# Depthwise convolution in the non-final blocks: partial sums of six channel tiles held in two PSUM banks, with a new split of the taps over the projection and attention steps

A Trainium2 kernel in raw Bass, reviewed for correctness before it was run.

## The reference

~~~python
import math
import jax, jax.numpy as jnp
from jax import lax
import numpy as np
D_MODEL = 1024
BATCH = 1
SEQ = 2048
DEPTH = 1
DEC_BATCH = 1
DEC_SEQ = 32
PAST_LEN = 4096
CHUNK = 64
WINDOW = 128
WINDOW_CHUNKS = WINDOW // CHUNK
HEAD_DIM = 64
N_HEADS = D_MODEL // HEAD_DIM
N_KV_HEADS = max(1, N_HEADS // 8)
GROUP = N_HEADS // N_KV_HEADS
ATTN_WIDTH = N_HEADS * HEAD_DIM
KV_WIDTH = N_KV_HEADS * HEAD_DIM
CONV_CHANNELS = D_MODEL
CONV_WIDTH = 31
N_BRANCHES = 2
D_FF = ((8 * D_MODEL + 3 * 256 - 1) // (3 * 256)) * 256
N_BUCKETS = 32
MAX_DISTANCE = 128
EPS = 1e-6
NEG_INF = -1e30
IN_WIDTH = ATTN_WIDTH + 2 * KV_WIDTH + 2 * CONV_CHANNELS + N_BRANCHES * D_MODEL
kernel_name = "hybrid_swa_sink_conformer_conv_stream_step"
def rmsnorm(x, g):
    xf = x.astype(jnp.float32)
    y = xf * lax.rsqrt(jnp.mean(xf * xf, axis=-1, keepdims=True) + EPS)
    return (y * g.astype(jnp.float32)).astype(x.dtype)
def layernorm(x, g, b):
    xf = x.astype(jnp.float32)
    mu = jnp.mean(xf, axis=-1, keepdims=True)
    xc = xf - mu
    y = xc * lax.rsqrt(jnp.mean(xc * xc, axis=-1, keepdims=True) + EPS)
    return (y * g.astype(jnp.float32) + b.astype(jnp.float32)).astype(x.dtype)
def t5_bucket(rel):
    half = N_BUCKETS // 2
    max_exact = half // 2
    ret = jnp.where(rel > 0, half, 0)
    n = jnp.abs(rel)
    nf = jnp.maximum(n, 1).astype(jnp.float32)
    large = max_exact + (jnp.log(nf / max_exact) / math.log(MAX_DISTANCE / max_exact)
                         * (half - max_exact)).astype(jnp.int32)
    large = jnp.minimum(large, half - 1)
    return ret + jnp.where(n < max_exact, n, large)
def rel_bias(table, rel):
    b = table[t5_bucket(rel)].astype(jnp.float32)
    return jnp.transpose(b, (2, 0, 1)).reshape(N_KV_HEADS, GROUP, rel.shape[0], rel.shape[1])
def sink_attention(q, k, v, bias, valid, sink):
    scale = HEAD_DIM ** -0.5
    s = jnp.einsum('bcqkgd,bcjkd->bckgqj', q.astype(jnp.float32), k.astype(jnp.float32)) * scale + bias
    s = jnp.where(valid[None, :, None, None, None, :], s, NEG_INF)
    sk = sink.astype(jnp.float32).reshape(1, 1, N_KV_HEADS, GROUP, 1, 1)
    m = jnp.maximum(jnp.max(s, axis=-1, keepdims=True), sk)
    p = jnp.exp(s - m)
    denom = jnp.sum(p, axis=-1, keepdims=True) + jnp.exp(sk - m)
    o = jnp.einsum('bckgqj,bcjkd->bcqkgd', p / denom, v.astype(jnp.float32))
    return o.astype(q.dtype)
def split_projection(h, w_in):
    B, T = h.shape[0], h.shape[1]
    z = h @ w_in
    idx = [ATTN_WIDTH, ATTN_WIDTH + KV_WIDTH, ATTN_WIDTH + 2 * KV_WIDTH,
           ATTN_WIDTH + 2 * KV_WIDTH + CONV_CHANNELS, ATTN_WIDTH + 2 * KV_WIDTH + 2 * CONV_CHANNELS]
    q, k, v, u_a, u_b, gl = jnp.split(z, idx, axis=-1)
    q = q.reshape(B, T, N_KV_HEADS, GROUP, HEAD_DIM)
    k = k.reshape(B, T, N_KV_HEADS, HEAD_DIM)
    v = v.reshape(B, T, N_KV_HEADS, HEAD_DIM)
    u = u_a * jax.nn.sigmoid(u_b)
    g = jax.nn.sigmoid(gl).reshape(B, T, N_BRANCHES, D_MODEL)
    return q, k, v, u, g
def prompt_attention(q, k, v, table, sink):
    B, T = q.shape[0], q.shape[1]
    n_c = T // CHUNK
    pad = WINDOW_CHUNKS * CHUNK
    qb = q.reshape(B, n_c, CHUNK, N_KV_HEADS, GROUP, HEAD_DIM)
    def band(t):
        tp = jnp.pad(t, ((0, 0), (pad, 0), (0, 0), (0, 0)))
        tp = tp.reshape(B, n_c + WINDOW_CHUNKS, CHUNK, N_KV_HEADS, HEAD_DIM)
        return jnp.concatenate([tp[:, i:i + n_c] for i in range(WINDOW_CHUNKS + 1)], axis=2)
    J = (WINDOW_CHUNKS + 1) * CHUNK
    rel = jnp.arange(J)[None, :] - pad - jnp.arange(CHUNK)[:, None]
    key_pos = jnp.arange(n_c)[:, None] * CHUNK - pad + jnp.arange(J)[None, :]
    valid = key_pos >= 0
    o = sink_attention(qb, band(k), band(v), rel_bias(table, rel), valid, sink)
    return o.reshape(B, T, ATTN_WIDTH)
def sample_attention(q, k_all, v_all, table, sink):
    B, S = q.shape[0], q.shape[1]
    J = k_all.shape[1]
    rel = jnp.arange(J)[None, :] - WINDOW - jnp.arange(S)[:, None]
    valid = jnp.ones((1, J), dtype=bool)
    o = sink_attention(q[:, None], k_all[:, None], v_all[:, None], rel_bias(table, rel), valid, sink)
    return o.reshape(B, S, ATTN_WIDTH)
def conv_branch(u_hist, w_dw, b_dw, ln_g, ln_b, w_pw):
    rhs = w_dw.reshape(CONV_WIDTH, 1, CONV_CHANNELS).astype(u_hist.dtype)
    y = lax.conv_general_dilated(u_hist, rhs, window_strides=(1,), padding='VALID',
                                 dimension_numbers=('NWC', 'WIO', 'NWC'),
                                 feature_group_count=CONV_CHANNELS) + b_dw
    y = jax.nn.silu(layernorm(y, ln_g, ln_b))
    return y @ w_pw
def merge_and_ffn(x, attn, conv, g, w_out, g_post_mix, g_pre_ffn, w_ffn_gate, w_ffn_up, w_ffn_down, g_post_ffn):
    m = g[:, :, 0] * attn + g[:, :, 1] * conv
    x = x + rmsnorm(m @ w_out, g_post_mix)
    h = rmsnorm(x, g_pre_ffn)
    f = (jax.nn.silu(h @ w_ffn_gate) * (h @ w_ffn_up)) @ w_ffn_down
    return x + rmsnorm(f, g_post_ffn)
def setup_inputs(seed: int = 0) -> dict:
    key = jax.random.key(seed)
    ks = jax.random.split(key, 22)
    nrm = jax.random.normal
    f32 = jnp.float32
    return {
        "x_prompt": nrm(ks[0], (BATCH, SEQ, D_MODEL), f32),
        "x_sample": nrm(ks[1], (DEC_BATCH, DEC_SEQ, D_MODEL), f32),
        "cache_k": nrm(ks[2], (DEPTH, DEC_BATCH, WINDOW, N_KV_HEADS, HEAD_DIM), f32),
        "cache_v": nrm(ks[3], (DEPTH, DEC_BATCH, WINDOW, N_KV_HEADS, HEAD_DIM), f32),
        "state_conv": 0.5 * nrm(ks[4], (DEPTH, DEC_BATCH, CONV_WIDTH - 1, CONV_CHANNELS), f32),
        "rel_bias_table": 0.5 * nrm(ks[5], (N_BUCKETS, N_HEADS), f32),
        "attn_sink": 0.5 * nrm(ks[6], (DEPTH, N_HEADS), f32),
        "g_pre_mix": 1.0 + 0.1 * nrm(ks[7], (DEPTH, D_MODEL), f32),
        "w_in": nrm(ks[8], (DEPTH, D_MODEL, IN_WIDTH), f32) * D_MODEL ** -0.5,
        "w_dw": nrm(ks[9], (DEPTH, CONV_WIDTH, CONV_CHANNELS), f32) * CONV_WIDTH ** -0.5,
        "b_dw": 0.02 * nrm(ks[10], (DEPTH, CONV_CHANNELS), f32),
        "ln_g": 1.0 + 0.1 * nrm(ks[11], (DEPTH, CONV_CHANNELS), f32),
        "ln_b": 0.02 * nrm(ks[12], (DEPTH, CONV_CHANNELS), f32),
        "w_conv_out": nrm(ks[13], (DEPTH, CONV_CHANNELS, D_MODEL), f32) * CONV_CHANNELS ** -0.5,
        "w_out": nrm(ks[14], (DEPTH, D_MODEL, D_MODEL), f32) * D_MODEL ** -0.5,
        "g_post_mix": 1.0 + 0.1 * nrm(ks[15], (DEPTH, D_MODEL), f32),
        "g_pre_ffn": 1.0 + 0.1 * nrm(ks[16], (DEPTH, D_MODEL), f32),
        "w_ffn_gate": nrm(ks[17], (DEPTH, D_MODEL, D_FF), f32) * D_MODEL ** -0.5,
        "w_ffn_up": nrm(ks[18], (DEPTH, D_MODEL, D_FF), f32) * D_MODEL ** -0.5,
        "w_ffn_down": nrm(ks[19], (DEPTH, D_FF, D_MODEL), f32) * D_FF ** -0.5,
        "g_post_ffn": 1.0 + 0.1 * nrm(ks[20], (DEPTH, D_MODEL), f32),
    }
def reference(x_prompt, x_sample, cache_k, cache_v, state_conv, rel_bias_table, attn_sink,
              g_pre_mix, w_in, w_dw, b_dw, ln_g, ln_b, w_conv_out, w_out, g_post_mix,
              g_pre_ffn, w_ffn_gate, w_ffn_up, w_ffn_down, g_post_ffn):
    yp = x_prompt
    ys = x_sample
    kp_l, vp_l, cp_l, ks_l, vs_l, cs_l = [], [], [], [], [], []
    for l in range(DEPTH):
        h = rmsnorm(yp, g_pre_mix[l])
        q, k, v, u, g = split_projection(h, w_in[l])
        attn = prompt_attention(q, k, v, rel_bias_table, attn_sink[l])
        u_hist = jnp.pad(u, ((0, 0), (CONV_WIDTH - 1, 0), (0, 0)))
        conv = conv_branch(u_hist, w_dw[l], b_dw[l], ln_g[l], ln_b[l], w_conv_out[l])
        kp_l.append(k[:, -WINDOW:])
        vp_l.append(v[:, -WINDOW:])
        cp_l.append(u[:, -(CONV_WIDTH - 1):])
        yp = merge_and_ffn(yp, attn, conv, g, w_out[l], g_post_mix[l], g_pre_ffn[l],
                           w_ffn_gate[l], w_ffn_up[l], w_ffn_down[l], g_post_ffn[l])
        h = rmsnorm(ys, g_pre_mix[l])
        q, k, v, u, g = split_projection(h, w_in[l])
        k_all = jnp.concatenate([cache_k[l], k], axis=1)
        v_all = jnp.concatenate([cache_v[l], v], axis=1)
        attn = sample_attention(q, k_all, v_all, rel_bias_table, attn_sink[l])
        u_hist = jnp.concatenate([state_conv[l], u], axis=1)
        conv = conv_branch(u_hist, w_dw[l], b_dw[l], ln_g[l], ln_b[l], w_conv_out[l])
        ks_l.append(k_all[:, -WINDOW:])
        vs_l.append(v_all[:, -WINDOW:])
        cs_l.append(u_hist[:, -(CONV_WIDTH - 1):])
        ys = merge_and_ffn(ys, attn, conv, g, w_out[l], g_post_mix[l], g_pre_ffn[l],
                           w_ffn_gate[l], w_ffn_up[l], w_ffn_down[l], g_post_ffn[l])
    return (yp, ys, jnp.stack(kp_l), jnp.stack(vp_l), jnp.stack(cp_l),
            jnp.stack(ks_l), jnp.stack(vs_l), jnp.stack(cs_l))
_drawn_inputs = setup_inputs
def setup_inputs(seed=0):
    import zlib
    import numpy as np
    out = dict(_drawn_inputs(seed))
    spreads = {}
    factors = {'attn_sink': 8.0, 'ln_b': 3.53}
    for name, (base, spread) in spreads.items():
        noise = np.random.default_rng([zlib.crc32(name.encode()), seed]).standard_normal(out[name].shape)
        drawn = base * np.exp(spread * noise) if base else spread * noise
        out[name] = __import__('jax').numpy.asarray(drawn.astype(out[name].dtype))
    for name, factor in factors.items():
        out[name] = (out[name] * factor).astype(out[name].dtype)
    return out
~~~

## The kernel before

This version passed the check below.

Parts that the change does not touch are left out, as marked.

~~~python
from contextlib import ExitStack
import numpy as np
import concourse.bass as bass
from concourse import mybir
F32 = mybir.dt.float32
F32R = mybir.dt.float32r
ACT = mybir.ActivationFunctionType
ALU = mybir.AluOpType
P = 128
D = 1024
KT = D // P
HD = 64
NH = 16
FF = 2816
FT = FF // P
SEQ = 2048
S = 32
WIN = 128
TAPS = 31
HIST = TAPS - 1
T = 512
NB = SEQ // T
TX = T + S
UW = HIST + T + HIST + S
YW = UW - HIST
YS = T + HIST
WIN0 = TX - P
SR = P - S
NEG = -1e30
EPS = 1e-6
ND = 3 * P
KINDS = (["glu_b", "glu_a"] * KT + ["q"] * KT + ["k", "v"] + ["gate"] * 2 * KT + ["conv"] * KT
         + ["out"] * KT + ["ffn_gate", "ffn_up"] * FT + ["down"] * FT)
NS = len(KINDS)
S_Q = 2 * KT
S_K = S_Q + KT
S_A = S_K + 2
S_C = S_A + 2 * KT
S_W = S_C + KT
S_F = S_W + KT
S_D = S_F + 2 * FT
HALF_W = KT // 2
HALF_D = FT // 2
BY_ACT = ("glu_b", "q", "gate", "ffn_gate")
BY_DVE = ("glu_a", "k", "v", "conv", "ffn_up")
RAW = 3
UNITS = 4 * (T // P)
def build(nc, x_prompt, x_sample, w_stream, w_dw, gains, sink, table, onehot, ident, g_post,
# ... lines 49 to 51 left out
    with ctx:
# ... lines 53 to 130 left out
        PS = ctx.enter_context(nc.psum_tensor("PS", [P, 8, T], F32))
        toep_dram = nc.dram_tensor("toep_dram", [P, NH * ND], F32, kind="Internal").ap()
        def sem(name):
            return ctx.enter_context(nc.semaphore(name))
# ... lines 135 to 188 left out
        def post_tile(b, tt, second):
            return 8 * b + tiles(b) * second + tt
        U0 = [UNITS * b for b in range(NB)]
        def groups(b):
            return [(0, TX // 2, 0), (TX // 2, TX // 2, 1)] if ext(b) else [(0, T, 0)]
        def cols(b):
            return TX if ext(b) else T
        def zbank(b, s):
            if not ext(b):
                return s % 2
            return 0 if S_A <= s < S_C else 2 * (s % 2)
        def z(b, s):
            k = zbank(b, s)
# ... lines 202 to 216 left out
        def o_half(b, half, tt, second):
            if half == 0 and tt < 2 and stash_of(b, second) is not None:
                return stash_of(b, second)[rows(tt), tt, :]
            return PS[rows(tt), obank(b, half, tt), :]
        def pair(b, tt, second):
            if not second:
                k = 4 + 2 * (tt % 2)
                return k, k + 1
            if ext(b):
                k = 2 * (tt % 4)
                return k, k + 1
            return tt, tt + 4
        def split_step(b, s):
            g = G(b, s) + 1
            if s == S_F or (s == 0 and b):
                return None
            return g if g < NB * NS else None
        def s0_at(s, b):
            if ext(b):
                return None, None, None
            n, k = tiles(b + 1), s - S_D
            start = k // 2 if k % 2 == 0 and k // 2 < n else None
            trans = (k - 1) // 2 if k % 2 == 1 and (k - 1) // 2 < n else None
            out = (k - 2) // 2 if k >= 2 and k % 2 == 0 and (k - 2) // 2 < n else None
            return start, trans, out
        def post_order(b):
            n = tiles(b)
            if ext(b):
                first, lags, count = [(tt, None, None, None) for tt in range(n)], (2 * n, 0, 1, 2), n + 2
            else:
                first, lags, count = [], (0, 2, 3, 4), n + 4
            return first + [tuple(i - lag if 0 <= i - lag < n else None for lag in lags)
                            for i in range(count)]
        def up_out(eng, b, kp):
            eng.wait_ge(z_dve, by_dve(b, S_F + 2 * (2 * kp + 1) + 1))
        def s0_loads(b, tt):
            n = norm_tile(b, tt, 0)
            return sum(norm_tile(bb, t, 0) <= n and norm_tile(bb, t, 0) % 2 == n % 2
                       for bb in range(b + 1) for t in range(tiles(bb)))
        def conv_ops(s):
            return 7 if 4 <= s < S_A else 6 if S_A <= s < S_C else 0
        NCONV = KT * TAPS
        assert sum(conv_ops(s) for s in range(NS)) >= NCONV
        @block.sync
        def _(sp):
            def load_x(b, tt):
                n = norm_tile(b, tt, 0)
                if n >= 2:
                    sp.wait_ge(hlo_ok, n - 1)
                if tt == 4:
                    sp.dma_start(xs[n % 2][SR:P, :], x_sample).then_inc(xs_in[n % 2], 16)
                else:
                    r0 = b * T + tt * P
                    sp.dma_start(xs[n % 2][:], x_prompt[r0:r0 + P, :]).then_inc(xs_in[n % 2], 16)
            def load_weights(g):
                if g >= NB * NS:
                    return
                if g >= RAW:
                    sp.wait_ge(w_lo_ok, g - RAW + 1)
                sp.dma_start(w_raw[:, g % RAW, :], w_stream[g % NS]).then_inc(raw_in[g % RAW], 16)
            def bias_from(first, count, shift, dst):
                src = bass.AP(toep_dram.tensor, P - 1 + shift + first,
                              [[NH * ND - 1, P], [ND, NH], [1, count]])
                sp.dma_start(dst, src).then_inc(bias_in, 16)
            def store_y(b):
                m = post_tile(b, tiles(b) - 1, 1)
                sp.wait_ge(pn_ok, m + 1)
                sp.dma_start(y_prompt[b * T:(b + 1) * T, :].rearrange("(t p) d -> p t d", p=P),
                             x1[:, 0:4, :]).then_inc(y_out, 16)
                if ext(b):
                    sp.dma_start(y_sample, x1[SR:P, 4, :]).then_inc(y_out, 16)
            load_x(0, 0)
            for dst, src in ((ident_sb, ident), (gn, gains), (dw, w_dw), (sink_sb, sink),
                             (table_sb, table), (onehot_sb, onehot)):
                sp.dma_start(dst[:], src).then_inc(const_in, 16)
            sp.dma_start(ckv[:, 0, :], cache_k).then_inc(const_in, 16)
            sp.dma_start(ckv[:, 1, :], cache_v).then_inc(const_in, 16)
# ... lines 294 to 304 left out
            sp.dma_start(v_win_s[0:P - S, :], cache_v[S:P, :]).then_inc(win_out, 16)
            for b in range(NB):
                for s in range(NS):
                    load_weights(G(b, s) + RAW)
                    if s == 1 and b:
                        store_y(b - 1)
                    if s == 1 and ext(b):
                        sp.wait_ge(w_used, G(b, 0))
                        sp.dma_start(u[:, :, HIST + T:UW - S], state).then_inc(state_in, 16)
                    if b == 0 and s == S_A + 3:
                        sp.wait_ge(ttr_done, 16)
                        bias_from(0, P, 0, bias[:, :, 0:P])
                    if ext(b) and s == S_A + 2:
                        sp.wait_ge(win_ok, 4)
                        sp.dma_start(k_win_p, kwin[:, 0, :]).then_inc(win_out, 16)
                        sp.dma_start(v_win_p, kwin[:, 1, :]).then_inc(win_out, 16)
                        sp.dma_start(k_win_s[:, P - S:P], kwin_s[:, 0, 0:S]).then_inc(win_out, 16)
                        sp.dma_start(v_win_s[P - S:P, :], kwin_s[SR:P, 1, :]).then_inc(win_out, 16)
                    if ext(b) and s == S_C - 1:
                        sp.wait_ge(ttr_done, 4 * (U0[b] + 16))
                        bias_from(0, P, SR, bias[:, :, 0:P])
                    if s == S_C:
                        sp.wait_ge(pv_done, U0[b] + units(b))
                        sp.dma_start(gp[:], g_post).then_inc(gp_in, 16)
                    if s == S_W:
# ... lines 330 to 332 left out
                        if ext(b):
                            sp.dma_start(x1[SR:P, 4, :], x_sample).then_inc(x1_in, 16)
                            sp.wait_ge(u_saved, NB + 1)
                            sp.dma_start(conv_p, u_hist[:]).then_inc(win_out, 16)
                            sp.dma_start(conv_s, u_new[:]).then_inc(win_out, 16)
# ... lines 338 to 341 left out
            store_y(NB - 1)
            sp.wait_ge(y_out, 16 * (NB + 1))
            sp.wait_ge(win_out, 16 * 8)
        @block.gpsimd
        def _(pool):
            links = [0]
            def link(ins):
                links[0] += 1
                ins.then_inc(pool_chain, 1)
                pool.wait_ge(pool_chain, links[0])
            def split_lo(g):
# ... lines 353 to 392 left out
            for b in range(NB):
                for s in range(NS):
                    split_lo(split_step(b, s))
                    if S_A <= s < S_C:
                        i = s - S_A
                        for n in [i] if i < 15 else range(i, units(b)):
                            pool.wait_ge(rl_ok, U0[b] + n + 1)
                            nc.gpsimd.tensor_tensor(p[:], p[:], rl.unsqueeze(2).broadcast_to([P, 4, 2 * P]),
                                                    ALU.mult).then_inc(p_ok, 1)
                    if s == S_C:
                        pool.wait_ge(sig_ok, 2 * b + 1)
                        pool.wait_ge(o_out, (U0[b] + units(b)) // 2)
                        for t in range(KT):
                            nc.gpsimd.tensor_tensor(gates[:, t, 0:cols(b)], gates[:, t, 0:cols(b)],
                                                    q[:, t, 0:cols(b)], ALU.mult).then_inc(ga_ok, 1)
                    if s == S_F - 1:
                        for tt in range(tiles(b)):
# ... lines 410 to 423 left out
        def _(pe):
# ... lines 425 to 440 left out
            def feature_major(b, s, x_hi, x_lo, parts):
# ... lines 442 to 446 left out
                for k in range(KT):
                    if s == S_C:
                        pe.wait_ge(alo_ok, b * KT + k + 1)
                    hi, lo = (w[:, g % 2, k * P:(k + 1) * P] for w in (w_hi, w_lo))
# ... lines 451 to 494 left out
                    for k in range(KT):
                        hi, lo = h_hi[:, k, t0:t0 + P], h_lo[:, k, t0:t0 + P]
                        wk = [w[:, g % 2, k * P:(k + 1) * P] for w in (w_hi, w_lo)]
                        nc.tensor.matmul(out, hi, wk[0], start=k == 0, stop=False)
                        nc.tensor.matmul(out, hi, wk[1], start=False, stop=False)
                        last = nc.tensor.matmul(out, lo, wk[0], start=False, stop=k == KT - 1)
                last.then_inc(w_used, 1)
            def scores(b, n):
                tt, kv = n // 4, n % 2
                d = slice(HD * kv, HD * kv + HD)
                gu = U0[b] + n
                if kv == 0:
                    pe.wait_ge(qs_lo_ok, gu // 2 + 1)
                if gu:
                    pe.wait_ge(ttr_done, 4 * gu)
                for h in range(4):
                    out = PS[:, 2 + h // 2, (h % 2) * 2 * P:(h % 2 + 1) * 2 * P]
                    if tt < 4:
                        parts = [(out, k_hi[d, tt * P:tt * P + 2 * P], k_lo[d, tt * P:tt * P + 2 * P])]
                    else:
                        parts = [(out[:, 0:P], ck_hi[d, :], ck_lo[d, :]),
                                 (out[:, P:2 * P], k_hi[d, P + WIN0:P + TX], k_lo[d, P + WIN0:P + TX])]
                    for o, khi, klo in parts:
                        nc.tensor.matmul(o, qs_hi[d, h, :], khi, start=True, stop=False)
                        nc.tensor.matmul(o, qs_hi[d, h, :], klo, start=False, stop=False)
                        last = nc.tensor.matmul(o, qs_lo[d, h, :], khi, start=False, stop=True)
                last.then_inc(qk_done, 1)
            def transpose_probs(b, n):
                gu = U0[b] + n
                pe.wait_ge(p_ok, gu + 1)
                if gu:
                    pe.wait_ge(pt_lo_ok, gu)
                for kt in range(2):
                    for h in range(4):
                        last = nc.tensor.transpose(PS[:, 4 + kt, h * P:(h + 1) * P],
                                                   p[:, h, kt * P:(kt + 1) * P], ident_sb[:])
                last.then_inc(pt_done, 1)
            def times_values(b, n):
                tt, kv = n // 4, n % 2
                gu = U0[b] + n
                o = gu // 2
                pe.wait_ge(pt_lo_ok, gu + 1)
                if kv == 0 and o >= 2:
                    pe.wait_ge(o_out, o - 1)
                for kt in range(2):
                    vt = (6, 5)[kt] if tt == 4 else tt + kt
                    vh, vl = (v[:, vt, :, :].rearrange("p a d -> p (a d)")[:, kv * HD:kv * HD + P]
                              for v in (v_hi, v_lo))
                    out = PS[:, 6 + o % 2, :]
                    nc.tensor.matmul(out, vh, pt_hi[:, kt, :], start=kv == 0 and kt == 0, stop=False)
                    nc.tensor.matmul(out, vh, pt_lo[:, kt, :], start=False, stop=False)
                    last = nc.tensor.matmul(out, vl, pt_hi[:, kt, :], start=False,
                                            stop=kv == 1 and kt == 1)
                last.then_inc(pv_done, 1)
            def channel_means(b, ypieces):
                pe.wait_ge(conv_step, (b + 1) * NCONV)
                pe.wait_ge(pt_lo_ok, U0[b] + units(b))
                pe.wait_ge(o_out, (U0[b] + units(b)) // 2)
                for k in range(KT):
                    for c0, n, off in ypieces:
                        last = nc.tensor.matmul(PS[:, 4 + off, 0:n], ones[:], y[:, k, c0:c0 + n],
# ... lines 556 to 569 left out
            pe.wait_ge(toep_sb, 1)
            for b in range(NB):
                ypieces = [(0, T, 0)] + ([(YS, S, 1)] if ext(b) else [])
                for s in range(NS):
                    if s == 0:
                        pe.wait_ge(hlo_ok, norm_tile(b, tiles(b) - 1, 0) + 1)
                    if s == 0 and b:
                        pe.wait_ge(stash_ok, stashes(b - 1, 1))
                    if s == 1 and ext(b):
                        pe.wait_ge(pn_ok, post_tile(b - 1, 3, 1) + 1)
                    if s < S_A - 1:
                        feature_major(b, s, h_hi, h_lo, groups(b))
                    elif s == S_A - 1:
                        values_of(b, s)
                    elif s < S_C:
                        i = s - S_A
                        if i == 0:
                            result_out(pe, b, S_A - 1)
                            result_out(pe, b, S_A - 2)
                            if b:
                                pe.wait_ge(pn_ok, post_tile(b - 1, tiles(b - 1) - 1, 1) + 1)
# ... lines 591 to 640 left out
        def _(act):
            A = nc.scalar.activation
# ... lines 643 to 649 left out
            def sum_squares(b, tt, second):
# ... lines 651 to 665 left out
                else:
                    k = pair(b, tt, 0)[0]
                    squares = PS[r, k:k + 2, :]
                A(squares, src.rearrange("p (a n) -> p a n", a=2), ACT.Square, accum_out=ssq[r, n % 4:n % 4 + 1]).then_inc(ss_ok, 1)
            def normed_hi(b, tt, second):
                n = norm_tile(b, tt, second)
# ... lines 672 to 707 left out
            def output(b, n):
# ... lines 709 to 712 left out
                src = PS[:, 6 + gu // 2 % 2, :].rearrange("p (h t) -> p h t", h=4)
                A(q[:, 4 * hh:4 * hh + 4, t0:t0 + P - r0], src[:, :, r0:P], ACT.Copy).then_inc(o_out, 1)
            def probs_hi(b, n):
                gu = U0[b] + n
# ... lines 717 to 742 left out
            for b in range(NB):
# ... lines 744 to 746 left out
                for s in range(NS):
# ... lines 748 to 769 left out
                    if kind == "gate":
                        A(over(b, gates[:, r - S_A, 0:c]), z(b, r), ACT.Copy).then_inc(z_act, 1)
                    if kind == "ffn_gate":
                        if r - S_F >= 4:
# ... lines 774 to 790 left out
                    if s == S_C:
                        if not ext(b):
                            for kx in (k_hi, k_lo):
                                A(kx[:, 0:P], kx[:, T:T + P].bitcast(F32), ACT.Copy)
                            for vx in (v_hi, v_lo):
                                ins = A(vx[:, 0, 0:3:2, :], vx[:, 4, 0:3:2, :].bitcast(F32), ACT.Copy)
                            ins.then_inc(hist_ok, 1)
                        act.wait_ge(z_act, by_act(b, S_C - 1))
                        A(gates[:, 0:KT, 0:c], gates[:, 0:KT, 0:c], ACT.Sigmoid).then_inc(sig_ok, 1)
                        for k in range(KT):
# ... lines 801 to 805 left out
                        for piece in pieces:
                            ins = A(rs_bc[:, piece], rs_bc[:, piece], ACT.Sqrt)
                        ins.then_inc(std_ok, 1)
                        A(gates[:, KT:2 * KT, 0:c], gates[:, KT:2 * KT, 0:c], ACT.Sigmoid).then_inc(sig_ok, 1)
                        for k in range(KT):
# ... lines 811 to 813 left out
                            A(y[:, k, 0:yw], y[:, k, 0:yw], ACT.Silu, **args).then_inc(afull_ok, 1)
                    if kind == "conv":
                        t = r - S_C
                        act.wait_ge(m_ok, b * KT + t + 1)
                        A(h_hi[:, t, 0:c], gates[:, t, 0:c], ACT.Copy).then_inc(mhi_ok, 1)
# ... lines 819 to 824 left out
                    if s == S_F - 1:
# ... lines 826 to 828 left out
                        for _, norm, out, _ in post_order(b):
                            if norm == 2:
                                split_hi(G(b, S_F + 1))
                            if norm is not None:
                                sum_squares(b, norm, 1)
                            if out is not None:
                                normed_hi(b, out, 1)
                    if S_D - 1 <= s < NS - 1:
                        dd = s + 1 - S_D
                        kp = dd % HALF_D
# ... lines 839 to 844 left out
                        stash(b, 1)
                    if s == S_D + HALF_D + 1:
                        act.wait_ge(w_used, G(b, s - 1))
                        first_squares(b, 1)
                    if s >= S_D:
                        start, _, out = s0_at(s, b)
                        if out is not None:
                            normed_hi(b + 1, out, 0)
                        if start is not None:
                            sum_squares(b + 1, start, 0)
                act.wait_ge(w_used, G(b, NS - 1) + 1)
                if not ext(b):
                    split_hi(G(b + 1, 1))
                for tt in range(tiles(b)):
                    post_squares(b, tt, 1)
        @block.vector
        def _(dve):
            links = [0]
            def link(ins):
                links[0] += 1
                ins.then_inc(dve_chain, 1)
                dve.wait_ge(dve_chain, links[0])
            TT, STT = nc.vector.tensor_tensor, nc.vector.scalar_tensor_tensor
            def conv(b, first, count):
                n = YW if ext(b) else T
                if first == 0 and count and b:
                    dve.wait_ge(y_out, 16 * b)
                for o in range(first, min(first + count, NCONV)):
                    ct, k = 2 * (o // (2 * TAPS)) + o % 2, o % (2 * TAPS) // 2
                    out, src = y[:, ct, 0:n], u[:, ct, k:k + n]
                    if k == 0:
                        dve.wait_ge(z_dve, by_dve(b, 2 * ct + 1))
                        ins = nc.vector.tensor_scalar(out, src, dw[:, ct, 0:1], gn[:, 2, ct:ct + 1],
                                                      ALU.mult, ALU.add)
                    else:
                        dve.wait_ge(conv_step, b * NCONV + o - 1)
                        ins = STT(out, src, dw[:, ct, k:k + 1], out, ALU.mult, ALU.add)
                    ins.then_inc(conv_step, 1)
                return min(first + count, NCONV)
            def scale_rows(b, tt, second):
                n, r = norm_tile(b, tt, second), rows(tt)
                dve.wait_ge(rs_ok, n + 1)
                if second:
                    dve.wait_ge(hlo_ok, n - 1)
                src = x1[r, tt, :] if second else xs[n % 2][r, :]
                nc.vector.tensor_scalar(xs[n % 2][r, :], src, rstd[r, n % 4:n % 4 + 1], None,
                                        ALU.mult).then_inc(hs_ok, 1)
            def gains_in(b, tt, second):
                n = norm_tile(b, tt, second)
                dve.wait_ge(tr_done, n + 1)
                out = xs[n % 2][:].rearrange("p (c t) -> p c t", c=KT)
                for k, bank in enumerate(pair(b, tt, second)):
                    part = slice(4 * k, 4 * k + 4)
                    gain = gn[:, second, part].unsqueeze(2).broadcast_to([P, 4, P])
                    ins = TT(out[:, part, :], PS[:, bank, :].rearrange("p (c t) -> p c t", c=4), gain, ALU.mult)
                ins.then_inc(hf_ok, 1)
            def normed_lo(b, tt, second):
                n = norm_tile(b, tt, second)
                t0, r0 = (T, SR) if tt == 4 else (P * tt, 0)
                dve.wait_ge(hhi_ok, n + 1)
                TT(h_lo[:, :, t0:t0 + P - r0], xs[n % 2][:].rearrange("p (c t) -> p c t", c=KT)[:, :, r0:P],
                   h_hi[:, :, t0:t0 + P - r0].bitcast(F32), ALU.subtract).then_inc(hlo_ok, 1)
            def residual(b, tt, second):
                m, r = post_tile(b, tt, second), rows(tt)
                if tt == 0 and not second:
                    dve.wait_ge(gp_in, 16 * (b + 1))
                    dve.wait_ge(x1_in, 16 * (b + 1 + ext(b)))
                dve.wait_ge(prs_ok, m + 1)
                o = [o_half(b, half, tt, second) for half in range(2)]
                for half in range(2):
                    ins = STT(o[half], o[half], prs[r, tt, :], gp[r, second, half * T:(half + 1) * T],
                              ALU.mult, ALU.mult)
                link(ins)
                for half in range(2):
                    part = x1[r, tt, half * T:(half + 1) * T]
                    ins = TT(part, part, o[half], ALU.add)
                ins.then_inc(pn_ok, 1)
            def query_lo(b, n):
                gu, tt, hh = U0[b] + n, n // 4, n // 2 % 2
# ... lines 924 to 926 left out
            def score_max(b, n):
# ... lines 928 to 931 left out
                for h in range(4):
                    head = KT * kv + 4 * hh + h
                    nc.vector.tensor_tensor_reduce(
                        out=p[:, h, :], in0=PS[:, 2 + h // 2, (h % 2) * 2 * P:(h % 2 + 1) * 2 * P],
                        in1=bias[:, head, :], scale=1.0, scalar=sink_sb[:, head:head + 1],
                        op0=ALU.add, op1=ALU.max, accum_out=mx[:, h:h + 1]).then_inc(ttr_done, 1)
                dve.wait_ge(ttr_done, 4 * gu + 4)
                link(nc.vector.tensor_scalar(nmx, mx, -1.0, None, ALU.mult))
                head = KT * kv + 4 * hh
                TT(es_in, sink_sb[:, head:head + 4], nmx, ALU.add).then_inc(mx_ok, 1)
            def probs_lo(b, n):
                gu = U0[b] + n
                dve.wait_ge(pt_hi_ok, gu + 1)
                TT(pt_lo[:], PS[:, 4:6, :], pt_hi[:].bitcast(F32), ALU.subtract).then_inc(pt_lo_ok, 1)
            def denominator(b, n):
                gu = U0[b] + n
                dve.wait_ge(exp_ok, gu + 1)
                link(TT(lsum, lsum, es, ALU.add))
                nc.vector.reciprocal(rl, lsum).then_inc(rl_ok, 1)
            def masks(*parts):
# ... lines 952 to 966 left out
            for b in range(NB):
                c = cols(b)
                pieces = [(slice(0, T), 0)] + ([(slice(YS, YW), 1)] if ext(b) else [])
                done = 0
                for s in range(NS):
                    r = s - 1
# ... lines 973 to 975 left out
                    if kind == "glu_a":
                        ct, k0 = r // 2, zbank(b, r)
                        if ct == 0:
                            dve.wait_ge(setup_ok, 8)
                            link(nc.vector.tensor_copy(u[:, :, 0:HIST], u_hist[:]))
                            if ext(b):
                                dve.wait_ge(state_in, 16)
                        dve.wait_ge(z_act, by_act(b, r))
                        sg = tmp[:, ct % 2, :]
                        if ext(b):
                            TT(u[:, ct, HIST:HIST + TX // 2], PS[:, k0, 0:TX // 2], sg[:, 0:TX // 2], ALU.mult)
                            TT(u[:, ct, HIST + TX // 2:HIST + T], PS[:, k0 + 1, 0:T - TX // 2],
                               sg[:, TX // 2:T], ALU.mult)
                            TT(u[:, ct, UW - S:UW], PS[:, k0 + 1, T - TX // 2:TX // 2], sg[:, T:TX],
                               ALU.mult).then_inc(z_dve, 1)
                        else:
                            TT(u[:, ct, HIST:HIST + T], PS[:, k0, :], sg[:, 0:T], ALU.mult).then_inc(z_dve, 1)
                    if kind == "k":
                        dve.wait_ge(kv_hi_ok, 2 * b + 1)
                        if b:
                            dve.wait_ge(hist_ok, b)
                        TT(over(b, k_lo[:, P:P + c]), z(b, r), over(b, k_hi[:, P:P + c]).bitcast(F32),
                           ALU.subtract).then_inc(z_dve, 1)
                    if kind == "v":
                        dve.wait_ge(kv_hi_ok, 2 * b + 2)
                        if ext(b):
                            zw = PS[:, zbank(b, r) + 1, 0:P].rearrange("p (a d) -> p a d", a=2)
                            TT(v_lo[:, 5, 0:3:2, :], zw, v_hi[:, 5, 0:3:2, :].bitcast(F32), ALU.subtract)
                        zv = PS[:, zbank(b, r), :].rearrange("p (t a d) -> p t a d", t=4, a=2)
                        TT(v_lo[:, 1:5, 0:3:2, :], zv, v_hi[:, 1:5, 0:3:2, :].bitcast(F32),
                           ALU.subtract).then_inc(z_dve, 1)
                        if ext(b):
                            dve.wait_ge(z_dve, by_dve(b, r))
                            for o, hi, lo in (
                                    (kwin[:, 0, :], k_hi[:, T:T + P], k_lo[:, T:T + P]),
                                    (kwin[:, 1, :].rearrange("p (a d) -> p a d", a=2),
                                     v_hi[:, 4, 0:3:2, :], v_lo[:, 4, 0:3:2, :]),
                                    (kwin_s[:, 0, 0:S], k_hi[:, P + T:P + TX], k_lo[:, P + T:P + TX]),
                                    (kwin_s[SR:P, 1, :].rearrange("p (a d) -> p a d", a=2),
                                     v_hi[SR:P, 5, 0:3:2, :], v_lo[SR:P, 5, 0:3:2, :])):
                                TT(o, hi.bitcast(F32), lo.bitcast(F32), ALU.add).then_inc(win_ok, 1)
                    if s < S_A:
                        done = conv(b, done, conv_ops(s))
                    if S_A <= s < S_C:
                        i = s - S_A
                        for n in [i] if i < 15 else range(i, units(b)):
                            if n == 0:
                                query_lo(b, 0)
                            if b == 0 and n == 0:
                                dve.wait_ge(bias_in, 16)
                                masks(bias[:, :, 0:P], bias[0:P // 2, :, P + P // 2:2 * P])
                            if b == 0 and n == 4:
                                dve.wait_ge(bias_in, 32)
                                masks(bias[P // 2:P, :, 0:P // 2])
                            if n == 16:
                                dve.wait_ge(bias_in, 48)
                                masks(bias[:, :, P:2 * P - S])
                            score_max(b, n)
                            if n:
                                probs_lo(b, n - 1)
                            before = 2 if n <= 15 else 0
                            done = conv(b, done, before)
                            denominator(b, n)
                            if n % 2 == 1 and n + 1 < units(b):
                                query_lo(b, n + 1)
                            if n <= 15:
                                done = conv(b, done, conv_ops(s) - before)
                        if i == 15:
                            probs_lo(b, units(b) - 1)
                    if s == S_C:
                        assert done == NCONV
                        dve.wait_ge(conv_step, (b + 1) * NCONV)
                        nc.vector.tensor_copy(u_hist[:], u[:, :, T:T + HIST]).then_inc(u_saved, 1)
                        if ext(b):
                            nc.vector.tensor_copy(u_new[:], u[:, :, UW - HIST:UW]).then_inc(u_saved, 1)
                            dve.wait_ge(win_out, 16 * 6)
                        dve.wait_ge(mu_done, b + 1)
                        for k in range(KT):
                            for piece, off in pieces:
                                n = piece.stop - piece.start
                                ins = TT(y[:, k, piece], y[:, k, piece], PS[:, 4 + off, 0:n], ALU.subtract)
                            ins.then_inc(yc_ok, 1)
                        dve.wait_ge(var_acc, (b + 1) * KT)
                        for piece, off in pieces:
                            n = piece.stop - piece.start
                            ins = nc.vector.tensor_scalar(rs_bc[:, piece], PS[:, 6 + off, 0:n], EPS, None,
                                                          ALU.add)
                        ins.then_inc(var_ok, 1)
                        dve.wait_ge(std_ok, b + 1)
                        for piece, off in pieces:
                            link(nc.vector.reciprocal(rs_bc[:, piece], rs_bc[:, piece]))
                        yw = YW if ext(b) else T
                        for kk in range(KT + 2):
                            if kk < KT:
                                for piece, off in pieces:
                                    ins = TT(y[:, kk, piece], y[:, kk, piece], rs_bc[:, piece], ALU.mult)
                                ins.then_inc(yn_ok, 1)
                            if kk >= 2:
                                k = kk - 2
                                dve.wait_ge(afull_ok, b * KT + k + 1)
                                TT(act_lo[:, k, 0:yw], y[:, k, 0:yw], act_hi[:, k, 0:yw].bitcast(F32),
                                   ALU.subtract).then_inc(alo_ok, 1)
                    if kind == "conv":
                        t, k0 = r - S_C, zbank(b, r)
                        dve.wait_ge(sig_ok, 2 * b + 2)
                        if ext(b):
                            TT(gates[:, KT + t, T:TX], gates[:, KT + t, T:TX], PS[:, k0 + 1, 0:S], ALU.mult)
                        TT(gates[:, KT + t, 0:T], gates[:, KT + t, 0:T], PS[:, k0, :], ALU.mult).then_inc(z_dve, 1)
                        dve.wait_ge(z_dve, by_dve(b, r))
                        dve.wait_ge(ga_ok, b * KT + t + 1)
                        TT(gates[:, t, 0:c], gates[:, t, 0:c], gates[:, KT + t, 0:c], ALU.add).then_inc(m_ok, 1)
                        for tt in [t - 1] if 0 < t < KT - 1 else [t - 1, t] if t else []:
                            dve.wait_ge(mhi_ok, b * KT + tt + 1)
# ... lines 1089 to 1091 left out
                    if s == S_F - 1:
                        for post, norm, out, lo in post_order(b):
                            if lo is not None:
                                normed_lo(b, lo, 1)
                            if norm is not None:
                                scale_rows(b, norm, 1)
                            if out is not None:
                                gains_in(b, out, 1)
                            if post is not None:
                                residual(b, post, 0)
                    if kind == "ffn_up":
                        j = (r - S_F) // 2
                        dve.wait_ge(z_act, by_act(b, r))
                        TT(over(b, f[:, j, 0:c]), z(b, r), over(b, tmp[:, j % 2, 0:c]), ALU.mult).then_inc(z_dve, 1)
                    if S_D - 1 <= s < NS - 1:
                        dd = s + 1 - S_D
                        kp = dd % HALF_D
# ... lines 1109 to 1112 left out
                    if s >= S_D:
                        start, _, out = s0_at(s, b)
                        if out is not None:
                            gains_in(b + 1, out, 0)
                        if start is not None:
                            scale_rows(b + 1, start, 0)
                        if out is not None:
                            normed_lo(b + 1, out, 0)
                for tt in range(tiles(b)):
# ... lines 1122 to 1152 left out
_OUTS = [("y_prompt", (SEQ, D)), ("y_sample", (S, D)), ("k_win_p", (P, P)), ("v_win_p", (P, P)),
         ("conv_p", (P, KT, HIST)), ("k_win_s", (P, P)), ("v_win_s", (P, P)), ("conv_s", (P, KT, HIST))]
def kernel(x_prompt, x_sample, cache_k, cache_v, state_conv, rel_bias_table, attn_sink, g_pre_mix,
# ... lines 1156 to 1180 left out
    for name, a in ins.items():
        arrays[f"in_{name}"] = np.ascontiguousarray(a)
        args.append(nc.dram_tensor(f"in_{name}", a.shape, F32, kind="ExternalInput").ap())
    for name, shape in _OUTS:
        args.append(nc.dram_tensor(f"out_{name}", shape, F32, kind="ExternalOutput").ap())
# ... lines 1186 to 1194 left out
~~~

## The change

In the three blocks without the sample tail, the running sums of channel tiles 0 to 5 move from `y` in SBUF to PSUM banks 4 and 5, which stand idle until attention. Each middle tap then has only one SBUF tensor input, so it should compete less with GpSimd for the shared read port, and the last tap writes the finished row to `y`. The schedule becomes nine taps per projection step and four per attention step, so all PSUM work ends before the probability transposes need the banks. The last block keeps its old path because its row is wider than a bank.

~~~diff
--- before.py
+++ after.py
@@ -252,12 +252,15 @@
         def s0_loads(b, tt):
             n = norm_tile(b, tt, 0)
             return sum(norm_tile(bb, t, 0) <= n and norm_tile(bb, t, 0) % 2 == n % 2
                        for bb in range(b + 1) for t in range(tiles(bb)))
-        def conv_ops(s):
-            return 7 if 4 <= s < S_A else 6 if S_A <= s < S_C else 0
         NCONV = KT * TAPS
-        assert sum(conv_ops(s) for s in range(NS)) >= NCONV
+        IN_PSUM = 6 * TAPS
+        def conv_ops(b, s):
+            if ext(b):
+                return 7 if 4 <= s < S_A else 6 if S_A <= s < S_C else 0
+            return 9 if 4 <= s < S_A else 4 if S_A <= s < S_C else 0
+        assert all(sum(conv_ops(b, s) for s in range(NS)) >= NCONV for b in range(NB))
         @block.sync
         def _(sp):
             def load_x(b, tt):
                 n = norm_tile(b, tt, 0)
@@ -521,8 +524,10 @@
                 last.then_inc(qk_done, 1)
             def transpose_probs(b, n):
                 gu = U0[b] + n
                 pe.wait_ge(p_ok, gu + 1)
+                if n == 0 and not ext(b):
+                    pe.wait_ge(conv_step, b * NCONV + IN_PSUM)
                 if gu:
                     pe.wait_ge(pt_lo_ok, gu)
                 for kt in range(2):
                     for h in range(4):
@@ -871,15 +876,19 @@
                     dve.wait_ge(y_out, 16 * b)
                 for o in range(first, min(first + count, NCONV)):
                     ct, k = 2 * (o // (2 * TAPS)) + o % 2, o % (2 * TAPS) // 2
                     out, src = y[:, ct, 0:n], u[:, ct, k:k + n]
+                    acc = out
+                    if o < IN_PSUM and not ext(b):
+                        acc = PS[:, 4 + ct % 2, :]
+                        out = acc if k < TAPS - 1 else out
                     if k == 0:
                         dve.wait_ge(z_dve, by_dve(b, 2 * ct + 1))
                         ins = nc.vector.tensor_scalar(out, src, dw[:, ct, 0:1], gn[:, 2, ct:ct + 1],
                                                       ALU.mult, ALU.add)
                     else:
                         dve.wait_ge(conv_step, b * NCONV + o - 1)
-                        ins = STT(out, src, dw[:, ct, k:k + 1], out, ALU.mult, ALU.add)
+                        ins = STT(out, src, dw[:, ct, k:k + 1], acc, ALU.mult, ALU.add)
                     ins.then_inc(conv_step, 1)
                 return min(first + count, NCONV)
             def scale_rows(b, tt, second):
                 n, r = norm_tile(b, tt, second), rows(tt)
@@ -1014,9 +1023,10 @@
                                     (kwin_s[SR:P, 1, :].rearrange("p (a d) -> p a d", a=2),
                                      v_hi[SR:P, 5, 0:3:2, :], v_lo[SR:P, 5, 0:3:2, :])):
                                 TT(o, hi.bitcast(F32), lo.bitcast(F32), ALU.add).then_inc(win_ok, 1)
                     if s < S_A:
-                        done = conv(b, done, conv_ops(s))
+                        upto = NCONV if ext(b) else IN_PSUM
+                        done = conv(b, done, min(conv_ops(b, s), upto - done))
                     if S_A <= s < S_C:
                         i = s - S_A
                         for n in [i] if i < 15 else range(i, units(b)):
                             if n == 0:
@@ -1038,9 +1048,9 @@
                             denominator(b, n)
                             if n % 2 == 1 and n + 1 < units(b):
                                 query_lo(b, n + 1)
                             if n <= 15:
-                                done = conv(b, done, conv_ops(s) - before)
+                                done = conv(b, done, conv_ops(b, s) - before)
                         if i == 15:
                             probs_lo(b, units(b) - 1)
                     if s == S_C:
                         assert done == NCONV
~~~

## The check

The check is the build for the chip, then a run in the instruction-level simulator with its race detector on. The run must end, and the outputs must be finite and agree with the reference within bounds. The ways it can end:

A. it passes
B. a data race: two accesses to the same memory (SBUF, PSUM or DRAM) that nothing orders, a PSUM bank conflict among them
C. a semaphore race: a wait that different increments can meet, or an increment or clear that is not ordered with a wait and can change what the wait sees
D. deadlock or hang: instructions wait on each other for ever, whether the build finds the cycle, the simulator stops, or the run times out
E. NaN or inf turns up in an output or on the way
F. wrong values: finite, but they differ from the reference by more than the check allows
G. a read of memory that was never written or still holds another tile's data, or an access out of bounds
H. the build refuses the kernel: no space, an operand or instruction that the hardware rules do not allow, or a check of the builder such as low-precision accumulation
I. the chip stops the program with an error

## The review, before the run

**Tap counts.** `NCONV` is 248 and `IN_PSUM` is 186. In a non-final block, steps 4 to 23 issue 20 × 9 = 180 taps. Step 24 issues `min(9, 6)` = 6 and step 25 issues none. Attention then has 16 × 4 = 64 slots for 62 taps, capped by `min(first + count, NCONV)`, so `done == NCONV` holds. The last block issues 22 × 7 = 154, and the 16 × 6 that follow are enough.

**Inputs ready.** Channel pairs start at taps 0, 62, 124 and 186, in steps 4, 10, 17 and 26. Their later `glu_a` results are handled in steps 4, 8, 12 and 16. The `kind` branch precedes `conv` within a step, so each `z_dve` wait names an earlier DVE instruction.

**Banks 4 and 5 on entry.**
- For b ≥ 1 the previous block's residual reads them on DVE. The first tap waits on `y_out, 16 * b`; that store waited on `pn_ok` for the last tile, which comes after the residual's last read. ACT's squares precede `prs_ok`, which the residual waits for.
- For b = 0, the first norm's `gains_in` reads reach `hlo_ok`, then PE, then the z results DVE waits for. `pe.wait_ge(toep_sb, 1)` stands before the block loop and appears to close the table setup, part of which is not shown.
- Between entry and attention, z uses `s % 2`, which is banks 0 and 1. The next block's norms use banks 4 to 7 only from `S_D`. No other engine is seen in banks 4 and 5 meanwhile.

**Banks 4 and 5 on exit.** The transposes wait on `conv_step, b * NCONV + IN_PSUM`, so taps 0 to 185 have completed. Taps from 186 on use `y`. `p_ok` already implies this order through `rl_ok` and DVE program order. No cycle appears, because DVE issues all 186 taps before `score_max(b, 0)` and none needs a transpose.

**Read after write within a bank.** Tap o reads what tap o−2 wrote. The wait `conv_step >= b * NCONV + o - 1` covers taps up to o−2.

**Bank reuse between pairs: the least trusted place.** Tap 60 reads bank 4 for the last time, and tap 62 (`k == 0`) overwrites it. Taps 61 and 63 do the same on bank 5, and the pattern recurs at taps 122 to 125. The `k == 0` branch waits only on `z_dve`, satisfied long before. Tap 61's wait reaches only tap 59. So this write after read rests on DVE program order alone. The write-after-write pair is covered, since tap 60 waited for tap 58. The Trainium skill's VectorE page records same-engine staleness for read-after-write; here an in-order engine has streamed tap 60's operand before tap 62 starts. A detector that demands completion before any conflicting access would still report it. In `scale_rows`, `dve.wait_ge(hlo_ok, n - 1)` guards a same-engine case of this kind, which keeps the doubt alive.

**Operands.** `PS[:, 4 + ct % 2, :]` is [128, 512], matching n = T. Each STT has one PSUM input (`acc`) and one SBUF tensor (`src`), within the single-PSUM-input rule on the skill's PSUM page. Output is fp32, and `k == 0` writes the full bank before any read. At tap 30 `out` stays `y`, so all 512 columns exist for `channel_means`.

**Other effects.** Fewer taps at step 25 remove some incidental waits. The k and v residues there are consumed by PE through `z_dve`, so nothing shown relied on them. `conv_step` is incremented only by DVE. The fp32 summation order is unchanged. The last block's first tap and its transposes are as before.

Chances: A 0.59, B 0.31, C 0.01, D 0.02, E 0.01, F 0.02, G 0.01, H 0.02, I 0.01.

Forecast: A

## The result

The version failed with a data race.

~~~text
RaceCondition: Single-core race (core 0)
WRITE(PS) without proper synchronization with prior op READ(PS) which is DVE instruction #85, but this WRITE is only synchronized with DVE instructions through #84.
Prior Instruction I-25685 : DVE TensorScalarPtr wait:S[conv_step]>=59 out=[dt.float32@y_56_set:[[4592, 128], [1, 512]]] in=[dt.float32@u_51_set+30:[[4832, 128], [1, 512]], dt.float32@dw_89_set+30:[[248, 128], [1, 1]], dt.float32@PS_set+2048:[[4096, 128], [1, 512]]] op0=AluOpType.mult reverse0=False op1=AluOpType.add reverse1=False apply_transpose=False is_tensor_scalar_addr=False is_scalar_tensor_tensor=True is_tensor_tensor_scan=False negate_second_output=False  update:S[conv_step]++1
Current Instruction I-25689 : DVE TensorScalarPtr wait:S[z_dve]>=3 out=[dt.float32@PS_set+2048:[[4096, 128], [1, 512]]] in=[dt.float32@u_51_set+1208:[[4832, 128], [1, 512]], dt.float32@dw_89_set+62:[[248, 128], [1, 1]], dt.float32@gn_90_set+18:[[40, 128], [1, 1]]] op0=AluOpType.mult reverse0=False op1=AluOpType.add reverse1=False apply_transpose=False is_tensor_scalar_addr=False is_scalar_tensor_tensor=False is_tensor_tensor_scan=False negate_second_output=False  update:S[conv_step]++1
Prior Instruction Traceback:
  File 
~~~

## The repair

A later version passed the same check. Against the failing version:

~~~diff
--- before.py
+++ after.py
@@ -875,18 +875,20 @@
                 if first == 0 and count and b:
                     dve.wait_ge(y_out, 16 * b)
                 for o in range(first, min(first + count, NCONV)):
                     ct, k = 2 * (o // (2 * TAPS)) + o % 2, o % (2 * TAPS) // 2
                     out, src = y[:, ct, 0:n], u[:, ct, k:k + n]
                     acc = out
                     if o < IN_PSUM and not ext(b):
                         acc = PS[:, 4 + ct % 2, :]
                         out = acc if k < TAPS - 1 else out
+                    if k == 0 and o > 1:
+                        dve.wait_ge(conv_step, b * NCONV + o - 1)
                     if k == 0:
                         dve.wait_ge(z_dve, by_dve(b, 2 * ct + 1))
                         ins = nc.vector.tensor_scalar(out, src, dw[:, ct, 0:1], gn[:, 2, ct:ct + 1],
                                                       ALU.mult, ALU.add)
                     else:
                         dve.wait_ge(conv_step, b * NCONV + o - 1)
                         ins = STT(out, src, dw[:, ct, k:k + 1], acc, ALU.mult, ALU.add)
                     ins.then_inc(conv_step, 1)
                 return min(first + count, NCONV)
~~~

## Why

The fault is a write-after-read on a PSUM bank, both accesses by VectorE, when a bank passes from one channel tile to the next. These lines make the sums share a bank:

`acc = PS[:, 4 + ct % 2, :]`
`out = acc if k < TAPS - 1 else out`

Channel tiles 0, 2 and 4 all use bank 4, and tiles 1, 3 and 5 all use bank 5. Before the change each channel tile had its own row of `y`. The first tap of a tile then overwrote nothing that an earlier tap of the block was reading, and the `k == 0` branch needed only its `z_dve` wait. The change kept that branch as it was.

**The two instructions.** The prior one waits for `S[conv_step]>=59`. With `b * NCONV + o - 1` that is b = 0, o = 60. Its operands agree: `u_51_set+30` and `dw_89_set+30` are channel tile 0, k = 30, the last tap. It reads `PS_set+2048`, which is 4 × 512 elements and so bank 4, and writes `y`.

The current one reads `u_51_set+1208`. A row of `u` has UW = 604 columns, so this is channel tile 2, k = 0. `dw_89_set+62` is 2 × 31, which agrees. That is tap 62, and its output is `PS_set+2048`, bank 4 again.

**What orders them.** In block 0, steps 4 to 9 issue taps 0 to 53, and step 10 issues taps 54 to 62. The last `conv_step` wait before tap 62 belongs to tap 61 and asks for 60 increments, so it covers taps 0 to 59. Tap 60 makes the 61st.

Tap 62's own wait is `S[z_dve]>=3`. The third `z_dve` increment belongs to the `glu_a` handled at step 6, so it says nothing of tap 60. The message says the same: the read is DVE instruction #85, and the write is synchronized only through #84.

The write-after-write pair is sound. The previous writer of bank 4 is tap 58, which lies inside the covered range.

**The repair.** It adds, ahead of the branch:

`if k == 0 and o > 1:`
`dve.wait_ge(conv_step, b * NCONV + o - 1)`

For o = 62 the wait asks for 61 increments, so taps 0 to 60 have completed, including the last read of bank 4. For o = 63 it asks for 62, which covers tap 61 and bank 5. Taps 124 and 125 have the same need and get the same cover, in every block on the PSUM path.

This is a real wait on completion, so it orders the pair rather than hiding it from the detector. It cannot block for ever, because the increments come from VectorE instructions issued earlier in the same queue.

The condition also fires at o = 186 and 187, and at the first taps of the later pairs in the last block. There the target is a row of `y` that no earlier tap of the block uses, and the version before the change passed without this wait there. `o > 1` leaves out the first pair, whose banks were last used by other work. The later version passed, so those entries were ordered already.

The new tap schedule, `upto`, and the PE wait on `b * NCONV + IN_PSUM` are unchanged by the repair and have no part in this race.

**Not settled.** The failing run stopped at the first pair, so reports at taps 63, 124 and 125 were not run, and no output of that version was compared. What the extra waits cost in time is not shown.

## On a chip

Probably little or none, but this is not measured: both accesses are on VectorE, tap 61 stands between them, and tap 62 would have to write a column before tap 60 had read it. The Trainium skill's page "VectorE: DVE Perf Modes" measures stale data only for a same-engine read-after-write, which one intervening op removes, and it gives no figure for a write-after-read between two instructions. Apart from TensorE writes from different row tiles, the collision rule for PSUM banks concerns two different engines, so it does not apply to this VectorE pair.

## The review in hindsight

The review found the exact place. It named taps 60 and 62 on bank 4, worked out that "Tap 61's wait reaches only tap 59", and saw that the `k == 0` branch waits only on `z_dve`. It even wrote that "A detector that demands completion before any conflicting access would still report it." It then chose A, with 0.31 on B.

The step that went wrong is "here an in-order engine has streamed tap 60's operand before tap 62 starts". That is an argument about the engine, while the check is a simulator with its race detector on. It was assumed, not checked, that the detector accepts program order on one engine for a write-after-read.

The code held a strong hint, though not a proof. `dve.wait_ge(hlo_ok, n - 1)` in `scale_rows` guards a reuse of `xs[n % 2]` whose last reader, `normed_lo` of norm n − 2, also runs on VectorE. By then VectorE has already waited for `hhi_ok` of that norm, so among the lines shown this wait has only the same-engine write-after-read to guard. The review cited the line and let it merely keep "the doubt alive". A version that passed carried that wait, and the new reuse carried none, so B should have led.

The rest stands: the tap counts, bank entry and exit, the write-after-write pair and the operand rules are consistent with the repaired version passing.

## What to carry to other kernels

When a change moves data from a buffer with one slot per item to one whose slots rotate, each new item's first write after the first round becomes a reuse; check that some wait covers the slot's last read and its last write. This holds even when reader and writer are both on VectorE, because this race detector does not take VectorE's program order as completion. Count which increment the last wait before the write asks for, and compare it with the increment that the last reader makes; here it was 60 against 61. Look first at the branch that starts a new item, since its old waits were chosen when no other item shared its slot.
